# A change to a kernel

A Trainium2 kernel in Tile. Each change is traced through the code before it is run; then its result is given, and at the end why.

## The inputs

From the reference program:

~~~python
D_MODEL = 1024
BATCH = 1
SEQ = 1024
DEPTH = 2
DEC_BATCH = 8
DEC_SEQ = 16
PAST_LEN = 1024
CHUNK = 64
HEAD_DIM = 64
SB_WIDTH = D_MODEL // 2
N_SB_HEADS = SB_WIDTH // HEAD_DIM
CONV_CH = D_MODEL - SB_WIDTH
CONV_WIDTH = 31
CONV_STATE = CONV_WIDTH - 1
N_C_HEADS = D_MODEL // HEAD_DIM
C_WIDTH = N_C_HEADS * HEAD_DIM
LEFT_CHUNKS = 8
BAND_PAST = LEFT_CHUNKS * CHUNK
REL_CLIP = 128
N_REL = 2 * REL_CLIP + 1
D_FF = 4 * D_MODEL
Q_BLOCK = 128
N_AB = (DEPTH + 1) // 2
N_C = DEPTH // 2
AB_IN = 3 * SB_WIDTH + 2 * CONV_CH
C_IN = 3 * C_WIDTH
RMS_EPS = 1e-6
LN_EPS = 1e-5
kernel_name = 'hybrid_streaming_sb_conv_chunkband_step'
_drawn_inputs = setup_inputs
def setup_inputs(seed: int = 0) -> dict:
    key = jax.random.key(seed)
    ks = jax.random.split(key, 24)
    f32 = jnp.float32
    nrm = lambda k, shape, scale: jax.random.normal(k, shape, f32) * scale
    c_win = min(BAND_PAST, PAST_LEN)
    return {
        'x_prompt': nrm(ks[0], (BATCH, SEQ, D_MODEL), 1.0),
        'x_sample': nrm(ks[1], (DEC_BATCH, DEC_SEQ, D_MODEL), 1.0),
        'cache_sb_k': nrm(ks[2], (N_AB, DEC_BATCH, PAST_LEN, N_SB_HEADS, HEAD_DIM), 1.0),
        'cache_sb_v': nrm(ks[3], (N_AB, DEC_BATCH, PAST_LEN, N_SB_HEADS, HEAD_DIM), 1.0),
        'cache_conv': nrm(ks[4], (N_AB, DEC_BATCH, CONV_STATE, CONV_CH), 0.5),
        'cache_band_k': nrm(ks[5], (N_C, DEC_BATCH, c_win, N_C_HEADS, HEAD_DIM), 1.0),
        'cache_band_v': nrm(ks[6], (N_C, DEC_BATCH, c_win, N_C_HEADS, HEAD_DIM), 1.0),
        'norm_mix': 1.0 + nrm(ks[7], (DEPTH, D_MODEL), 0.02),
        'norm_ffn': 1.0 + nrm(ks[8], (DEPTH, D_MODEL), 0.02),
        'norm_final': 1.0 + nrm(ks[9], (D_MODEL,), 0.02),
        'w_in_ab': nrm(ks[10], (N_AB, D_MODEL, AB_IN), D_MODEL ** -0.5),
        'w_out_ab': nrm(ks[11], (N_AB, SB_WIDTH + CONV_CH, D_MODEL), (SB_WIDTH + CONV_CH) ** -0.5),
        'dw_w': nrm(ks[12], (N_AB, CONV_WIDTH, CONV_CH), CONV_WIDTH ** -0.5),
        'dw_b': nrm(ks[13], (N_AB, CONV_CH), 0.02),
        'conv_ln_g': 1.0 + nrm(ks[14], (N_AB, CONV_CH), 0.02),
        'conv_ln_b': nrm(ks[15], (N_AB, CONV_CH), 0.02),
        'w_in_c': nrm(ks[16], (N_C, D_MODEL, C_IN), D_MODEL ** -0.5),
        'w_out_c': nrm(ks[17], (N_C, C_WIDTH, D_MODEL), C_WIDTH ** -0.5),
        'rel_bias': nrm(ks[18], (N_C, N_C_HEADS, N_REL), 0.5),
        'w_up': nrm(ks[19], (DEPTH, D_MODEL, D_FF), D_MODEL ** -0.5),
        'w_down': nrm(ks[20], (DEPTH, D_FF, D_MODEL), D_FF ** -0.5),
    }
def setup_inputs(seed=0):
    import zlib
    import numpy as np
    out = dict(_drawn_inputs(seed))
    spreads = {}
    factors = {'norm_final': 23.077,
     'dw_b': 3.184,
     'conv_ln_g': 18.354,
     'conv_ln_b': 17.067,
     'cache_sb_k': 11.651,
     'cache_band_k': 10.507,
     'norm_ffn': 5.084,
     'rel_bias': 18.222,
     'cache_band_v': 3.116}
    for name, (base, spread) in spreads.items():
        noise = np.random.default_rng([zlib.crc32(name.encode()), seed]).standard_normal(out[name].shape)
        drawn = base * np.exp(spread * noise) if base else spread * noise
        out[name] = __import__('jax').numpy.asarray(drawn.astype(out[name].dtype))
    for name, factor in factors.items():
        out[name] = (out[name] * factor).astype(out[name].dtype)
    return out
~~~

## The kernel

This version passes the check below. Parts that the changes do not touch are left out, as marked.

~~~python
from contextlib import ExitStack
import concourse.bass as bass
import concourse.tile as tile
from concourse import mybir
from concourse.masks import make_identity
from concourse._compat import with_exitstack
F32 = mybir.dt.float32
F32R = mybir.dt.float32r
AF = mybir.ActivationFunctionType
ALU = mybir.AluOpType
PSUM = bass.MemoryType.PSUM
DRAM = bass.MemoryType.DRAM
P = 128
D = 1024
KC = 8
T = 1152
TP = 1024
TAPS = (26, 36, 38, 24)
G = 384
NG = 3
# ... lines 21 to 26 left out
UP = CW - 1 + TP
US = CW - 1 + 16
UW = UP + 8 * US
# ... lines 30 to 32 left out
NS = slice(TP, T)
# ... lines 34 to 37 left out
class Step:
    def __init__(self, pe, go, dve=0.0, name=None, after=None, lag=0.0):
        self.pe, self.go, self.dve, self.name, self.after, self.lag = pe, go, dve, name, after, lag
# ... lines 41 to 48 left out
        for n, steps in enumerate(lists):
# ... lines 50 to 82 left out
    def tile(self, shape, dtype, tag, name):
        return self.pool.tile(shape, dtype, tag=tag, name=name, bufs=self.bufs.get(tag, 1))
# ... lines 85 to 87 left out
    def tile(self, shape, dtype, tag, name):
        return self.pool.tile([P, self.n], dtype, self.tag, name)[:, :shape[1]]
@with_exitstack
def tile_trunk(ctx, tc, ins, outs):
# ... lines 92 to 97 left out
    put = nc.gpsimd.dma_start
# ... lines 99 to 104 left out
    dram = ctx.enter_context(tc.tile_pool(name="dram", bufs=1, space=DRAM))
# ... lines 106 to 114 left out
    for t, n in ((norms, "norms"), (dw, "dw"), (cvec, "cvec")):
        (nc.scalar.dma_start if n == "norms" else put)(t, ins[n])
# ... lines 117 to 120 left out
    for i in range(2):
        mv = mask1[:, i, :].rearrange("p (b t) -> p b t", t=16)
        nc.gpsimd.affine_select(mv, mv, pattern=[[-16, 4], [0, 16]], compare_op=ALU.is_ge, fill=NEG, base=0,
                                channel_multiplier=1)
        nc.gpsimd.affine_select(mv, mv, pattern=[[16, 4], [0, 16]], compare_op=ALU.is_ge, fill=NEG, base=15,
                                channel_multiplier=-1)
        if i == 0:
            nc.gpsimd.affine_select(mv, mv, pattern=[[-16, 4], [-1, 16]], compare_op=ALU.is_gt, fill=NEG, base=0,
                                    channel_multiplier=1)
    for b in range(4):
        for i in range(2):
            put(masks[32 * b + 16 * i:32 * b + 16 * i + 16, :, 64:128], mask1[16 * b:16 * b + 16])
    cat_d = [dram.tile([KC, P, T], F32, name=f"cat_d{l}") for l in range(2)]
    x_d = dram.tile([P, KC, T], F32, name="x_d")
    xm_d = [dram.tile([P, KC, T], F32, name=f"xm_d{l}") for l in range(2)]
    xr_d = [dram.tile([KC, P, T], F32, name=f"xr_d{l}") for l in range(2)]
    hb_d = [dram.tile([7, NF // 2, P, TH], F32, name=f"hb_d{l}") for l in range(2)]
    hs_d = [dram.tile([NF // 4, P, 3, 2, 2, P], F32, name=f"hs_d{l}") for l in range(2)]
    def split(hi, lo, src):
        ACT(hi, src, AF.Copy)
        return tt(lo, src, f(hi), ALU.subtract)
# ... lines 142 to 146 left out
    def load_split(src, pl, name, n=512, st=None, hl=None):
# ... lines 148 to 151 left out
        split(hl[:, 0, :n], hl[:, 1, :n], st[:, :n])
        return hl
    def load_w(src, name, ks, pl=None):
        got = {}
        for half in range(2):
            mine = [k for k in ks if k // 4 == half]
            if mine:
                lo, n = min(mine), max(mine) - min(mine) + 1
                hl = load_split(src[:, lo * P:(lo + n) * P], pl or sp, f"{name}_{half}", n * P)
                got.update({k: (hl, (k - lo) * P) for k in mine})
        return got
    def dense(ps, w, act, g, ks, per=12):
        todo = [(k, a, b) for k in ks for a, b in SPLIT]
        def some(i):
            def go():
                for n in range(i, min(i + per, len(todo))):
                    k, a, b = todo[n]
                    hl, at = w()[k]
                    mm(ps()[:, :G], hl[:, a, at:at + P], act[g][k // 4][b][:, k % 4, :], start=n == 0,
                       stop=n == len(todo) - 1)
            return go
        return [Step(min(per, len(todo) - i) * G * PASS, some(i)) for i in range(0, len(todo), per)]
    def place(c, i, dtype, name):
        return hpool.tile([P, T], dtype, tag=f"a{c}{i}", name=f"{name}_{c}{i}")
    class Part:
        def __init__(self, tiles, g, half, i, name):
            self.tiles, self.g, self.half, self.i, self.name = tiles, g, half, i, name
        def __getitem__(self, at):
# ... lines 180 to 183 left out
            return self.tiles[key][rows, self.g * G:self.g * G + G][:, cols]
# ... lines 185 to 188 left out
    def new_hs(name):
        return [[new_h(g, half, name) for half in range(2)] for g in range(NG)]
    def rstd_of(r, pl, acc, scale, eps, name, pin=lambda ins: ins, cnt=NG):
# ... lines 192 to 215 left out
    def add_square(acc, x, pl, name):
        sq = pl.tile([P, G], F32, tag="t1" if acc is not None else "acc", name=f"sq_{name}")
# ... lines 218 to 228 left out
    def chunk_steps(n, got, ahead, h, ks, evac, name, depth=1, per=12):
        steps = [Step(0.0, lambda: [ahead(n + d) for d in range(depth + 1)], 1200.0)]
        for g in range(NG):
# ... lines 232 to 237 left out
            steps.append(Step(0.0, lambda g=g, ps=ps: evac(ps(), g), 470.0))
        return steps
    def halves_steps(n, got, ahead, h, ks, evac, name):
        early, late = [Step(0.0, lambda: [ahead(n + d) for d in range(2)], 1200.0)], []
        for g in range(NG):
# ... lines 243 to 249 left out
            late += [two, Step(0.0, lambda g=g, ps=ps: evac(ps(), g), 470.0)]
        return early, late
    def chunks_steps(ns, got, ahead, h, ks, evac, name, depth=1):
        steps = [Step(0.0, lambda: [ahead(n) for n in range(ns[0], ns[-1] + depth + 1)])]
        for g in range(NG):
            for n in ns:
# ... lines 256 to 261 left out
                steps.append(Step(0.0, lambda n=n, g=g, ps=ps: evac(n, ps(), g), 470.0))
        return steps
    def expand(qs, kd, kl, q, k):
        for i in range(2):
            own = slice(64 * i, 64 * i + 64)
            oth = slice(64 - 64 * i, 128 - 64 * i)
# ... lines 268 to 273 left out
    class Cat:
        def __init__(self, layer, p, pl, direct=None):
            self.layer, self.p, self.pl, self.direct = layer, p, pl, direct
        def put(self, piece, rows, c0, n):
            if self.direct is None:
                put(cat_d[self.layer][self.p, rows, c0:c0 + n], piece[rows, :n])
                return
            at = c0
            while at < c0 + n:
                g = at // G
                m = min(c0 + n, g * G + G) - at
                hi, lo = (x[rows, self.p % 4, at - g * G:at - g * G + m] for x in self.direct[g][self.p // 4])
                split(hi, lo, piece[rows, at - c0:at - c0 + m])
                at += m
    def weigh_steps(vs, ends, wk, cat, i, t, blocks, name, scored):
# ... lines 289 to 309 left out
        def finish():
            own = slice(64 * i, 64 * i + 64)
# ... lines 312 to 315 left out
            for e in range(2):
                cols = slice(e * P, e * P + P)
                dst, rows = (piece, slice(0, 64)) if one and e == 0 else (tmp, slice(64, 128))
                ACT(dst[own, cols], av[rows, cols], AF.Identity, bias=ends()[rows, i, 2 * t + e:2 * t + e + 1])
            prior["weights"] = tt(piece[own, one:], av[0:64, one:256], tmp[own, one:], ALU.add)
            cat.put(piece, own, t * 256, 256)
# ... lines 322 to 326 left out
        def turns(gi):
            return Step(tcost(gi), lambda: turn(gi), 0.0, f"turn{name}{gi}", None if gi else scored, 4500)
# ... lines 329 to 333 left out
        return ([turns(gi) for gi in range(last + 1)]
                + [Step(sum(pcost(gi) for gi in range(last + 1)), prods, 330.0, f"out{name}", f"turn{name}{last}", lag)])
    def split_weigh_steps(vs, wk, cat, i, t, blocks, name, scored):
# ... lines 337 to 348 left out
        def turn(gi):
# ... lines 350 to 356 left out
            split(wh[:, :used], wl[:, :used], tp[:, :used])
# ... lines 358 to 367 left out
        def finish():
            own = slice(64 * i, 64 * i + 64)
# ... lines 370 to 374 left out
            cat.put(piece, own, t * 256, 256)
# ... lines 376 to 382 left out
        def turns(gi):
            return Step(tcost(gi), lambda: turn(gi), dcost(gi), f"turn{name}{gi}", None if gi else scored, 4500)
        lag = 4500 if cat.layer == 0 else 2500
        def prods(gi):
            if gi < last:
                return Step(pcost(gi), lambda: prod(gi), 0.0, None, f"turn{name}{gi}", lag)
            return Step(pcost(gi), lambda: (prod(gi), finish()), 330.0, f"out{name}", f"turn{name}{gi}", lag)
        steps = [turns(0)]
# ... lines 391 to 397 left out
    def sample_caches(layer, p, pl):
# ... lines 399 to 401 left out
        for bg in range(2):
            if layer == 0:
                for c in range(4):
                    srcs["k", bg, c] = ins["sb_k"][p, bg * 4:bg * 4 + 4, :, c * 256:(c + 1) * 256]
            else:
                srcs["k", bg, 0] = ins["band_k"][p, bg * 2:bg * 2 + 2]
        for bg in range(2):
            for c in range(4 if layer == 0 else 1):
                srcs["v", bg, c] = ins["sb_v" if layer == 0 else "band_v"][p, bg, :, c * wide:(c + 1) * wide]
# ... lines 411 to 426 left out
    def sample_steps(layer, p, bg, s, wk, load, soft, cs):
# ... lines 428 to 433 left out
        def queries():
            for i in range(2):
                own = slice(64 * i, 64 * i + 64)
                src = s["qn"][own, bg * 64:bg * 64 + 64].rearrange("p (b q) -> p b q", q=16)
                ACT(qb[own].rearrange("p (b h q) -> p b h q", h=2, q=16)[:, :, i], src, AF.Copy)
        def keys(c):
# ... lines 440 to 443 left out
            for b in range(4):
                own = slice(32 * b, 32 * b + 32)
# ... lines 446 to 465 left out
        def prod(k4):
# ... lines 467 to 469 left out
            for j in range(4):
                v = load("v", bg, (4 * k4 + j) // nv)
                for b in range(4):
                    own = slice(32 * b, 32 * b + 32)
# ... lines 474 to 484 left out
        return ([Step(100.0, queries, 0.0, f"q{name}")]
                + [Step(1300.0 * nz / nk, lambda c=c: keys(c), 0.0, None, f"q{name}", 3000) for c in range(nk)],
                [Step(215.0, new_keys, 2700.0 if layer == 0 else 1600.0, f"new{name}")],
                [Step(436.0 if k4 else 545.0, lambda k4=k4: turn(k4), 0.0, f"st{name}{k4}", f"new{name}",
                      6000 if layer == 0 else 4000) for k4 in range(nz)],
                [Step(2000.0, lambda k4=k4: prod(k4), 0.0, f"o{name}{k4}", f"st{name}{k4}", 1200) for k4 in range(nz)]
                + [Step(109.0, spread, 240.0, None, f"o{name}{nz - 1}", 1200)])
# ... lines 492 to 496 left out
    def sample_out(cat, wk, p):
        box = {}
        def cs(bg, tq):
            if bg == 0:
                box["t"] = wk.tile([P, P], F32, tag="cs", name=f"cs{cat.layer}{p}")
            for i in range(2):
                own = slice(64 * i, 64 * i + 64)
                dst = box["t"][own, bg * 64:bg * 64 + 64].rearrange("p (b q) -> p b q", q=16)
                nc.vector.tensor_copy(dst, tq[own, 0:P].rearrange("p (b h q) -> p b h q", h=2, q=16)[:, :, i])
            if bg == 1:
                cat.put(box["t"], slice(0, P), TP, P)
        return cs
    def pipeline(jobs, carry):
        steps = []
        for first, second, tail in jobs:
            h = (len(carry) + 1) // 2
            steps += [first] + carry[:h] + [second] + carry[h:]
            carry = tail
        return steps, carry
    def mixer0():
        with ExitStack() as st:
            ep = Bufs(st.enter_context(pool("early0")), sg=3, kp=2)
            cp = Bufs(st.enter_context(pool("cache0")), ct=3)
            qb = ep.tile([P, P], F32, "qb", "qb0")
            nc.gpsimd.memset(qb, 0.0)
            maskd = ep.tile([P, P], F32R, "maskd", "maskd")
            unit = ep.tile([P, P], F32R, "unit", "unit")
            rp = Bufs(st.enter_context(pool("rstd0")), rv=4)
            pp = Bufs(st.enter_context(pool("pair0")), ve=2)
            wk = Bufs(st.enter_context(pool("work0")), wt=4, wts=1, cat=2)
            S = {"qb": qb}
            order = []
            for e in (0, 1):
                order += [16 + e, 12 + e]
            for p in range(4):
                mine = [p, 4 + p, 8 + p]
                if 1 <= p < 3:
                    mine[1:1] = [16 + p + 1, 12 + p + 1]
                order += mine
            ks = range(KC)
            got, ahead = weights_ahead([(ins["w_in_ab"][n], ks) for n in order], "wi")
            at = {n: i for i, n in enumerate(order)}
# ... lines 539 to 545 stand in the diff
                if g == 0:
                    assert c < 2 or tapped[c - 2] == CW
                    us[c] = cv.tile([P, UW], F32, "u", f"u{c}")
                    nc.gpsimd.memset(us[c][:, 0:CW - 1], 0.0)
                    dma(us[c][:, UP:].rearrange("p (b t) -> p b t", t=US)[:, :, 0:CW - 1], ins["conv_in"][:, c])
                for dst, src, r in u_parts(c, ps, g):
                    if g == 2:
                        ACT(dst, src, AF.Sigmoid)
                        continue
                    tt(dst, src, r, ALU.mult)
                    ACT(dst, dst, AF.Sigmoid)
                    tt(dst, dst, r, ALU.mult)
            def u_parts(c, ps, g):
                n = G if g < 2 else TP - 2 * G
                o = CW - 1 + g * G
                parts = [(us[c][:, o:o + n], ps[:, :n], rstd[g][:, :n])]
                if g == 2:
                    parts.append((us[c][:, UP:].rearrange("p (b t) -> p b t", t=US)[:, :, CW - 1:],
                                  ps[:, n:G].rearrange("p (b t) -> p b t", t=16), None))
                return parts
            def value(c, ps, g):
                for dst, src, _ in u_parts(c, ps, g):
                    tt(dst, src, dst, ALU.mult)
                if g == 2:
                    put(outs["conv_p"][c], us[c][:, TP:UP])
                    put(outs["conv_s"][c], us[c][:, UP:].rearrange("p (b t) -> p b t", t=US)[:, :, 16:])
            def tap(c, j):
                if j == 0:
                    ys[c] = cv.tile([P, T], F32, "y", f"y{c}")
                u, y = us[c], ys[c]
                wj = dw[:, c, j:j + 1]
                pairs = ((y[:, 0:TP], u[:, j:j + TP]),
                         (y[:, TP:].rearrange("p (b t) -> p b t", t=16),
                          u[:, UP:].rearrange("p (b t) -> p b t", t=US)[:, :, j:j + 16]))
                with tc.issue_after(prior["weights"].ins) if prior else ExitStack():
                    for dst, src in pairs:
                        if j == 0:
                            nc.vector.tensor_scalar(dst, src, wj, cvec[:, 0, c:c + 1], ALU.mult, ALU.add)
# ... lines 584 to 589 stand in the diff
            taps = [Step(0.0, lambda c=c, j=j: tap(c, j), 1340.0) for c in range(4) for j in range(CW)]
            def ag(c):
                return (chunk_steps(at[16 + c], got, ahead, h, ks, lambda ps, g: gate(c, ps, g), f"g{c}")
                        + chunk_steps(at[12 + c], got, ahead, h, ks, lambda ps, g: value(c, ps, g), f"a{c}"))
            def start():
                sg, kp = (ep, "sg", TP), (ep, "kp", TP + P)
                places = (((sg, 2), (sg, 2), (sg, 2), (kp, 2)),
                          ((kp, 2), ((pp, "sq", T), 3), ((pp, "sk", T), 3)),
                          (((pp, "vs", 2048), 5), ((pp, "sv", T), 3)))
                both = wk.tile([P, TP + P], F32, "sgs", "accs")
                accs.extend([both[:, :G], both[:, G:2 * G], wk.tile([P, 512], F32, "wts", "acc2")[:, :G]])
                xs = {}
                def tokens(g, i):
                    (pl, tag, w), n = places[g][i]
                    c0 = sum(m for _, m in places[g][:i])
                    t = pl.tile([P, w], F32, tag, f"x{g}{i}")[:, :n * G].rearrange("p (c t) -> p c t", c=n)
                    dma(t, ins["x"][g, :, c0:c0 + n, :])
                    xs.update({(g, c0 + c): t[:, c, :] for c in range(n)})
                def weights(n, half):
                    src = ins["w_in_ab"][order[n]][:, half * 512:half * 512 + 512]
                    st[n, half] = (src, staging(src, f"wf{n}{half}"))
                def ready(n, half):
                    src, t = st[n, half]
                    hl = None
                    if n > 1:
                        tag = ("q0", "q1", "k0", "k1")[2 * n - 4 + half]
                        hl = ep.tile([P, TP], F32R, tag, f"hf{n}{half}").rearrange("p (a t) -> p a t", a=2)
                    hl = load_split(src, sp, f"wf{n}{half}", st=t, hl=hl)
                    got.setdefault(n, {}).update({4 * half + k: (hl, k * P) for k in range(4)})
                def halves(g, half):
                    for c in range(4 * half, 4 * half + 4):
                        n0.split(xs[g, c], c, slice(g * G, g * G + G))
                def scaled():
                    for c in range(KC):
                        x = xs[2, c]
                        stt(x, x, norms[:, 0, c:c + 1], rstd[2], ALU.mult, ALU.mult)
                        split(*(t[:, c % 4, :] for t in n0.h[2][c // 4]), x)
                def squares(g):
                    for c in range(KC):
                        n0.square(xs[g, c], c, slice(g * G, g * G + G), c == 0)
# ... lines 630 to 669 left out
                n0.rows[0]()
                for n in range(3):
                    evacs[n](ps[n, 0], 0)
                ready(3, 0)
                ready(3, 1)
                sums(1, 1)
                squares(1)
                for n in (3, 2):
                    sums(n, 3 - n)
                evacs[3](ps[3, 0], 0)
                n0.rows[1]()
                squares(2)
                for n in range(3):
                    evacs[n](ps[n, 1], 1)
                sums(3, 1)
                n0.rows[2]()
                scaled()
                evacs[3](ps[3, 1], 1)
                sums(0, 2)
                sums(1, 2)
                ahead(4)
                sums(2, 2)
                for n in range(3):
                    evacs[n](ps[n, 2], 2)
                sums(3, 2)
                evacs[3](ps[3, 2], 2)
                tri = wk.tile([P, P], F32, "wn", "tri")
                nc.gpsimd.memset(tri, 0.0)
                nc.gpsimd.affine_select(tri, tri, pattern=[[-1, P]], compare_op=ALU.is_gt, fill=NEG, base=0,
                                        channel_multiplier=1)
                nc.vector.tensor_copy(maskd, tri)
                nc.vector.tensor_copy(unit, ident)
            def proj(p):
                steps = []
                for n, tag in enumerate(("sq", "sk", "sv")):
                    def evac(ps, g, n=n, tag=tag):
                        if g == 0:
                            S[tag, p] = pp.tile([P, T], F32, tag, f"{tag}0{p}")
                        if g < 2:
# ... lines 709 to 716 stand in the diff
                q, k = S["sq", p], S["sk", p]
                expand(qs, kd, kl, q, k)
                S["qn"] = pp.tile([P, P], F32, "qn", f"qn0{p}")
                S["kn"] = pp.tile([P, P], F32, "kn", f"kn0{p}")
                ACT(S["qn"], q[:, TP:], AF.Copy, scale=0.125)
                ACT(S["kn"], k[:, TP:], AF.Copy)
            def differences(p):
                v = S["sv", p]
                ends = S["ends", p] = pp.tile([P, 2, 8], F32, "ve", f"ve{p}")
                for i in range(2):
                    for rows in (slice(0, 64), slice(64, 128)):
                        ACT(ends[rows, i], v[64 * i:64 * i + 64, P - 1:TP:P], AF.Copy)
                tt(v[:, 1:TP][:, ::-1], v[:, 0:TP - 1][:, ::-1], v[:, 1:TP][:, ::-1], ALU.subtract)
                ACT(v[:, 0:1], v[:, 0:1], AF.Copy, scale=-1.0)
            def expand_v(p, g):
                v = S["sv", p]
                if g == 0:
                    differences(p)
                tp = bank(f"vt0{p}{g}")
                for i in range(3):
                    c = (3 * g + i) * P
                    nc.tensor.transpose(tp[:, i * P:(i + 1) * P], v[:, c:c + P], ident)
                n = 3 if g < 2 else 2
                ACT(vs[:, 3 * g:3 * g + n], tp[:, :n * P].rearrange("p (j h d) -> p j h d", j=n, h=2), AF.Copy)
                if g == 2:
                    S["vn"] = pp.tile([P, P], F32, "vn", f"vn0{p}")
                    ACT(S["vn"], tp[:, 2 * P:3 * P], AF.Copy)
            def stick(keep, n):
                if n < 512:
                    nc.vector.tensor_tensor_scan(keep[:, 0:n][:, ::-1], keep[:, 0:n][:, ::-1],
                                                 ones[:, 0:1].to_broadcast([P, n]), 1.0, ALU.mult, ALU.mult)
                    return
                even, odd = keep[:, 0:n:2], keep[:, 1:n:2]
                nc.vector.tensor_tensor_scan(even[:, ::-1], odd[:, ::-1], even[:, ::-1], 1.0, ALU.mult, ALU.mult)
                tt(odd[:, :n // 2 - 1], odd[:, :n // 2 - 1], even[:, 1:], ALU.mult)
            def attend(p, cat):
                def job(i, t):
                    ws = {}
                    def one(q):
                        n = (q + 1) * P
                        keep = ep.tile([P, TP], F32, "sg", f"sg{p}{i}{q}")
                        qc = slice(q * P, q * P + P)
# ... lines 759 to 777 left out
                    return (Step(cost(q0), lambda: one(q0), dcost(q0)),
                            Step(cost(q1), lambda: one(q1), dcost(q1), f"z{name}"),
                            weigh_steps(vs, lambda: S["ends", p], wk, cat, i, t, blocks, name, f"z{name}"))
                return [job(i, t) for i in range(2) for t in range(4)]
            def soft(bg, z, zn, s):
                tt(zn[:, 0:P], zn[:, 0:P], masks[:, 0, 64 - 64 * bg:192 - 64 * bg], ALU.add)
                w = wk.tile([P, TP + P], F32, "sgs", f"sgs{s['p']}{bg}")
                keep = ep.tile([P, TP + P], F32, "kp", f"kps{s['p']}{bg}")
                for src, c, n in ((zn, TP, P), (z[1], 512, 512), (z[0], 0, 512)):
                    ACT(w[:, c:c + n], src[:, :n], AF.Sigmoid)
                    ACT(keep[:, c:c + n], src[:, :n], AF.Sigmoid, scale=-1.0)
                stick(keep, TP + P)
                tt(w[:, 0:TP + P - 1], w[:, 0:TP + P - 1], keep[:, 1:TP + P], ALU.mult)
                s["w"] = w
            start()
            qs, kd, kl = ([ep.tile([P, TP], F32R, f"{n}{i}", f"{n}{i}") for i in range(2)] for n in "qkl")
            vs = pp.tile([P, 8, 2, HD], F32, "vs", "vs0")
            run(level(proj(0), taps[:TAPS[0]]))
            taps = taps[TAPS[0]:]
            carry, cat_t = [], None
            for p in range(4):
                S["p"] = p
                expand_qk(p)
                if p < 3:
                    fill = proj(p + 1)
                    if p < 2:
                        fill[10:10] = ag(p + 2)
                    n = TAPS[p + 1]
                    mix, now, taps = [], taps[:n], taps[n:]
                else:
                    cat_t = new_hs("cat0")
                    (first, fill), now = part_out(0, range(3), pp, cat_t), []
                    for s in taps:
                        s.pe = 900.0
                    mix = taps + conv_norm(lambda: (conv_pool.close(), Bufs(st.enter_context(pool("ln")), t1=3, yl=5))[1],
                                           cat_t)
                cat = Cat(0, p, wk, cat_t)
                jobs = attend(p, cat)
                body, left = pipeline(jobs[1:], jobs[0][2])
                steps = carry + [jobs[0][0]] + [Step(327.0, lambda p=p, g=g: expand_v(p, g)) for g in range(NG)]
                if p == 3:
# ... lines 819 to 825 stand in the diff
                    steps += carry
                cs = sample_out(cat, wk, p)
                load = sample_caches(0, p, cp)
                sample = two_samples(*(sample_steps(0, p, bg, S, wk, load, soft, cs) for bg in range(2)))
                run(level(merge(steps, sample, fill, mix), now))
            return cat_t
    def conv_norm(new_pool, cat_t):
        steps = []
        pools = []
        def norm(g):
            box = {}
            def load():
                if g == 0:
                    pools.append(new_pool())
                box["y"] = [pools[0].tile([P, G], F32, "yl", f"yl{g}{c}") for c in range(4)]
                for c in range(4):
                    put(box["y"][c], cat_d[0][4 + c, :, g * G:g * G + G])
            def centre():
                yl = box["y"]
                mu = bank(f"mu{g}")
                for c in range(4):
                    mm(mu[:, :G], ones, yl[c], start=c == 0, stop=c == 3)
                for c in range(4):
                    stt(yl[c], mu[:, :G], -1.0 / 512, yl[c], ALU.mult, ALU.add)
            def squares():
                yl, box["acc"] = box["y"], None
                for c in range(4):
                    box["acc"] = add_square(box["acc"], yl[c], pools[0], f"l{g}{c}")
            def scale():
                box["r"] = pools[0].tile([P, G], F32, "r", f"rl{g}")
                diag, box["rows"], _ = rstd_of(box["r"], pools[0], box["acc"], 1.0 / 512, LN_EPS, f"l{g}")
                diag(box["acc"])
            def out(c):
                y = box["y"][c]
                tt(y, y, box["r"], ALU.mult)
                s = pools[0].tile([P, G], F32, "t1", f"ls{g}{c}")
                gg, bb = cvec[:, 1, c:c + 1], cvec[:, 2, c:c + 1]
                ACT(s, y, AF.Sigmoid, bias=bb, scale=gg)
                ACT(y, y, AF.Identity, bias=bb, scale=gg)
                tt(y, y, s, ALU.mult)
                split(cat_t[g][1][0][:, c, :], cat_t[g][1][1][:, c, :], y)
            name = f"ln{g}"
            return ([Step(50.0, load, 0.0, f"l{name}"),
                     Step(2600.0, centre, 1900.0, f"c{name}", f"l{name}", 4000), Step(500.0, squares, 1400.0),
                     Step(700.0, scale, 1200.0, f"s{name}", f"c{name}", 5000),
                     Step(800.0, lambda: box["rows"](), 0.0, None, f"s{name}", 2500)]
                    + [Step(300.0, lambda c=c: out(c), 1500.0) for c in range(4)])
        for g in range(NG):
            steps += norm(g)
        return steps
    def ready_chunks(layer, chunks, pp, cat_t):
        steps = []
        for c in chunks:
            def go(c=c):
                cr = pp.tile([P, T], F32, "sk", f"cr{layer}{c}")
                dma(cr, cat_d[layer][c])
                for g in range(NG):
                    hi, lo = (x[:, c % 4, :] for x in cat_t[g][c // 4])
                    split(hi, lo, cr[:, g * G:g * G + G])
            steps.append(Step(300.0, go))
        return steps
    def read_back(layer, c):
# ... lines 888 to 890 left out
        dma(f(tiles[c, 1]), cat_d[layer][c])
    def split_back(cs, cat_t):
        def go(c, g):
            hi, lo = (x[:, c % 4, :] for x in cat_t[g][c // 4])
            split(hi, lo, f(lo))
        return [Step(100.0, lambda c=c, g=g: go(c, g), 550.0) for g in range(NG) for c in cs]
    def part_out(layer, ks, pp, cat_t):
        wo = ins["w_out_ab"] if layer == 0 else ins["w_out_c"]
        got, ahead = weights_ahead([(wo[fc], ks) for fc in range(KC)], f"wo{layer}a")
        steps, xo = [], {}
        def old(fc):
            if fc < KC and fc not in xo:
                xo[fc] = pp.tile([P, T], F32, ("sq", "sv")[fc % 2], f"xo{layer}{fc}")
                if layer == 0:
                    dma(xo[fc].rearrange("p (g t) -> p g t", g=NG), ins["x"][:, :, fc, :].rearrange("g p t -> p g t"))
                else:
                    dma(xo[fc], x_d[:, fc, :])
        for fc in range(KC):
            def evac(ps, g, fc=fc):
                xs = xo[fc][:, g * G:g * G + G]
                tt(xs, xs, ps[:, :G], ALU.add)
                if g == 2:
                    put(xm_d[layer][:, fc, :], xo[fc])
            steps.append(Step(0.0, lambda fc=fc: (old(fc), old(fc + 1))))
            steps += chunk_steps(fc, got, ahead, cat_t, ks, evac, f"oa{layer}{fc}", per=6)
        n = -(-len(SPLIT) * len(ks) // 6) + 1
        first = [steps[i] for i in (1, 2, 2 + n, 2 + 2 * n)]
        return first, [s for s in steps if s not in first]
    def mixer1(nx, win):
        h, rstd = nx.h, nx.r
        with ExitStack() as st:
            ep = Bufs(st.enter_context(pool("early1")), s=4, bp=2)
            cp = Bufs(st.enter_context(pool("cache1")), ct=2)
            pp = Bufs(st.enter_context(pool("pair1")))
            wk = Bufs(st.enter_context(pool("work1")), ss=1, wt=4, wts=2, cat=3, tot=4, mx0=4, mx1=4)
            qb = ep.tile([P, P], F32, "qb", "qb1")
            nc.gpsimd.memset(qb, 0.0)
            qs, kd, kl = ([ep.tile([P, TP], F32R, f"{n}{i}", f"{n}{i}") for i in range(2)] for n in "qkl")
            vs = pp.tile([P, 8, 2, 2, HD], F32R, "vs", "vs1")
            S = {"qb": qb}
            got, ahead = win
            ks = range(KC)
            def staged(p, n, ps, g):
# ... lines 934 to 940 left out
                if g == 0:
                    S[tag, p] = pp.tile([P, T], F32, tag, f"{tag}1{p}")
                tt(S[tag, p][:, g * G:g * G + G], ps[:, :G], rstd[g], ALU.mult)
                if g == 2 and n:
                    put(outs["c_k" if n == 1 else "c_v"][p], S[tag, p])
            def proj(p):
                if p == 0:
                    return (chunks_steps([0, 1], got, ahead, h, ks, lambda n, ps, g: staged(0, n, ps, g), "c")
                            + [Step(0.0, lambda: expand_qk(0))]
                            + chunk_steps(2, got, ahead, h, ks, lambda ps, g: staged(0, 2, ps, g), "c02"))
                steps = []
                for n in range(3):
                    def evac(ps, g, n=n):
                        staged(p, n, ps, g)
                    if (p, n) == (7, 2):
                        early, late = halves_steps(23, got, ahead, h, ks, evac, "c72")
                        late[-1].name = "p72"
                        S["late"] = late
# ... lines 959 to 963 left out
            def expand_qk(p):
                q, k = S["sq", p], S["sk", p]
                expand(qs, kd, kl, q, k)
                S["qn"] = pp.tile([P, P], F32, "qn", f"qn1{p}")
                S["kn"] = pp.tile([P, P], F32, "kn", f"kn1{p}")
                ACT(S["qn"], q[:, TP:], AF.Copy, scale=0.125)
                ACT(S["kn"], k[:, TP:], AF.Copy)
            def expand_v(p, g):
                v = S["sv", p]
# ... lines 973 to 977 left out
                tv = tp[:, :G].rearrange("p (j h d) -> p j h d", j=3, h=2)
                dst = vs[:, 3 * g:3 * g + n]
                split(dst[:, :, :, 0, :], dst[:, :, :, 1, :], tv[:, :n])
                if g == 2:
                    S["vn"] = pp.tile([P, P], F32, "vn", f"vn1{p}")
                    ACT(S["vn"], tp[:, 2 * P:3 * P], AF.Copy)
# ... lines 984 to 993 left out
            def biases(p):
                bs = S["bs", p] = wk.tile([P, 704], F32, "bs", f"bs{p}")
# ... lines 996 to 1000 left out
            def bias_p(p, i):
                bp = ep.tile([P, 640], F32, "bp", f"bp{p}{i}")
# ... lines 1003 to 1005 left out
                S["bp", p, i] = bp
            def attend(p, cat):
                def job(i, t):
                    ws = {}
                    def one(q):
# ... lines 1011 to 1013 left out
                        s = ep.tile([P, 640], F32, "s", f"s{p}{i}{q}")
                        pieces = []
                        qc = slice(q * P, q * P + P)
                        for c, m in ((0, n),) if n <= 512 else ((0, 384), (384, 256)):
                            z = bank(f"zc{p}{i}{q}{c}")
                            kc = slice(k0 + c, k0 + c + m)
                            mm(z[:, :m], qs[i][:, qc], kd[i][:, kc], start=True, stop=False)
                            mm(z[:, :m], qs[i][:, qc], kl[i][:, kc], start=False, stop=True)
                            pieces.append((z[:, :m], S["bp", p, i][:, b0 + c:b0 + c + m], c, m))
# ... lines 1023 to 1030 left out
                    return (Step(cost(q0), lambda: one(q0), 1100.0), Step(cost(q1), lambda: one(q1), 1100.0, f"z{name}"),
# ... lines 1032 to 1040 left out
            carry, cat_t = [], None
            for p in range(8):
                S["p"] = p
                if p == 6:
                    cat_t = new_hs("cat1")
                cat = Cat(1, p, wk, cat_t if p == 7 else None)
# ... lines 1047 to 1050 left out
                turned = [Step(327.0, lambda p=p, g=g: expand_v(p, g)) for g in range(NG)]
                steps = carry + [jobs[0][0]] + turned + [jobs[0][1]] + body
                if p == 7:
                    turned[0].after, turned[0].lag, turned[-1].name = "p72", 2000.0, "v7"
                    steps = (carry + [Step(0.0, lambda: read_back(1, 6), 0.0, "back")] + [*jobs[0][:2]] + turned + body)
                carry = left
                cs = sample_out(cat, wk, p)
                sample = [Step(0.0, lambda p=p: biases(p))]
                load = sample_caches(1, p, cp)
                sample += two_samples(*(sample_steps(1, p, bg, S, wk, load, soft, cs) for bg in range(2)))
                back = []
                if p < 7:
                    fill = proj(p + 1)
                else:
                    first, rest_out = part_out(1, range(3), pp, cat_t)
                    rest_out[0].after = "v7"
                    fill = S["late"] + split_back(range(3), cat_t) + first + rest_out
                    steps += carry
                    back = ([Step(0.0, lambda: [read_back(1, c) for c in range(3, 6)], 0.0, "backs", "p72")]
                            + split_back(range(3, 6), cat_t) + split_back([6], cat_t))
# ... lines 1071 to 1074 left out
                held = fill[-2:] if p < 7 else []
                mixed = merge(steps, sample, fill[:len(fill) - len(held)], back)
# ... lines 1077 to 1079 left out
            return cat_t
# ... lines 1081 to 1083 left out
        def tile(self, shape, dtype, tag, name):
            self.n += 1
            return self.places[(self.n - 1) % len(self.places)]
    def rest(layer, ks, cat, rst, mp, then, soon=None):
        name = f"m{layer}"
        def own(tag, dtype, n=T):
# ... lines 1090 to 1092 left out
        two_raw = own("xr", F32, 2 * T)
        spare = [two_raw[:, :T], two_raw[:, T:], own("xr2", F32), own("xr3", F32)]
        few = [own(f"hl{n}", F32R, 1024) for n in range(2)]
        third = own("th", F32R)
        temps = own("tm", F32, 2 * T)
        small = own("sm", F32R, 2 * P)
        low = [own(f"lo{n}", F32R) for n in range(3)]
# ... lines 1100 to 1126 left out
        nx = Next(2 * layer + 1, rst, Turns([extra[:, g * G:g * G + G] for g in range(NG)]), name)
# ... lines 1128 to 1132 left out
        def combine(c):
            x1, x2 = x[c], x[c + 4]
            w1, w2 = (norms[:, 2 * layer + 1, k:k + 1] for k in (c, c + 4))
            one, two = slice(0, TH), slice(TH, TP)
            d, t3, t2, t4 = (temps[:, n * TH:n * TH + TH] for n in range(4))
            sd = temps[:, 4 * TH:4 * TH + P]
            def halves(key, src, w):
                hi, lo = sample_combo(key, c) if key in ("s1", "s2", "sd") else (combo(key, c)[:, i] for i in range(2))
                if w is None:
                    split(hi, lo, src)
                else:
                    ACT(hi, src, AF.Copy, scale=w)
                    stt(lo, src, w, f(hi), ALU.mult, ALU.subtract)
# ... lines 1146 to 1159 left out
        def evac(n, ps, g):
            fc = order[n]
            xs = x[fc][:, g * G:g * G + G]
            tt(xs, xs, ps[:, :G], ALU.add)
            nx.square(xs, fc, slice(g * G, g * G + G), n == 0, add=nc.gpsimd.tensor_tensor)
            if g == NG - 1:
                put(xr_d[layer][fc], x[fc])
# ... lines 1167 to 1194 left out
        def seven(i, e):
# ... lines 1196 to 1234 left out
            else:
                split(parts[0], parts[1], src)
# ... lines 1237 to 1253 left out
        def put_pair(k, u, src):
            put(hb_d[layer][k, 2 * u:2 * u + 2].rearrange("m p t -> p m t"), src.rearrange("p (m t) -> p m t", m=2))
# ... lines 1256 to 1258 left out
        def sample_rows(u):
            if u < NU - 1:
                t = own("tm", F32R, 2 * T)
# ... lines 1262 to 1267 left out
        def sample_hidden(u):
# ... lines 1269 to 1276 left out
            split(hl[:, :, 0], hl[:, :, 1], y4)
            put(hs_d[layer][u, :, 0:2].rearrange("p e m a t -> p (e m a t)"), f(both))
            tt(d, y[:, 256:512], y[:, 0:256], ALU.subtract)
            hl = diff.rearrange("p (n a t) -> p n a t", n=2, a=2)
            split(hl[:, :, 0], hl[:, :, 1], d.rearrange("p (n t) -> p n t", n=2))
            put(hs_d[layer][u, :, 2].rearrange("p m a t -> p (m a t)"), f(diff))
        def units(u):
# ... lines 1284 to 1293 left out
            def sample(k):
# ... lines 1295 to 1297 left out
                if u not in samples:
                    samples[u] = bank(f"us{name}{u}")
# ... lines 1300 to 1394 left out
        NJ = NF // 2
# ... lines 1396 to 1417 left out
        def load_b(i):
            k, n, j = todos[i]
            if not braw:
                t = own("xr", F32, 2 * T)
                braw.extend(t[:, q * TH:q * TH + TH] for q in range(4))
                places[1] = f_r(t[:, 4 * TH:])
            cols = slice(0, TH) if n is None else slice(n * TQ, n * TQ + TQ)
            bs[i] = braw[i % 4][:, :cols.stop - cols.start]
            fetch(bs[i], hb_d[layer][k, j][:, cols])
        def temp_again():
            if "t" not in again:
                again["t"] = own("tm", F32R, 2 * T)
# ... lines 1430 to 1445 left out
        def split_b(i):
# ... lines 1447 to 1454 left out
            pinned(split(t[:, 0], t[:, 1], bs[i]))
# ... lines 1456 to 1494 left out
        for i, (k, n, j) in enumerate(todos):
            hi, lo = (i - 2, i - 2) if k in (3, 5) else (i - 3, i - 2)
            before = hi - 2
            if layer == 1 and k == 5:
                lo = 5 * NJ + 2 * j if j < 8 else i - 1 - (NJ - 1 - j)
                hi, before = lo - 1, lo - 4
# ... lines 1501 to 1503 left out
            at(max(hi, -1), 2, weights_hi, i)
            at(max(i - 2, -1), 3, split_b, i)
            at(max(lo, -1), 4, weights_lo, i)
# ... lines 1507 to 1523 left out
        def products(i, m):
            k, n, j = todos[i]
            first = k in heads and j == 0
            b, (w, _) = bs[i], ws[i]
            if first and (m, n) not in banks:
                banks[m, n] = bank(f"pd{layer}{k}{m}{n}")
            ps = banks[m, n][:, :b.shape[2]]
            for s, (a, h) in enumerate(SPLIT):
                mm(ps, w[:, a, m * P:m * P + P], b[:, h], start=first and s == 0, stop=j == NJ - 1 and s == 2,
# ... lines 1533 to 1565 left out
        late = range(len(todos) - 3, len(todos))
        def item(i):
# ... lines 1568 to 1570 left out
            if i in late:
                if i < late[-1]:
                    return
                whole = then(x, *final[k], n, sq if n is None else sq_of)
                for m in range(4):
                    for l in late:
# ... lines 1577 to 1608 left out
    class Next:
# ... lines 1610 to 1614 left out
        def acc(self, at, n):
            if self.accs:
                return self.accs[at // G]
            if self.sums is None:
                self.sums = self.rst.tile([P, T], F32, "acc", f"acc{self.name}")
            return self.sums[:, at:at + n]
        def split(self, xs, c, cols):
            tiles = chunks.setdefault(self.name, {})
            for i in range(2):
                if (c, i) not in tiles:
                    tiles[c, i] = place(c, i, F32R, self.name)
            hi, lo = (tiles[c, i][:, cols] for i in range(2))
            nw = norms[:, self.which, c:c + 1]
            ACT(hi, xs, AF.Copy, scale=nw)
            stt(lo, xs, nw, f(hi), ALU.mult, ALU.subtract)
        def square(self, xs, c, cols, first, add=tt):
            n = cols.stop - cols.start
            acc = self.acc(cols.start, n)
            if first:
# ... lines 1634 to 1638 left out
        def end(self, g, at=None, n=G, diag=True, **how):
            if self.all is None:
                self.all = self.rst.tile([P, T], F32, "r", f"r{self.name}")
            at = g * G if at is None else at
# ... lines 1643 to 1652 left out
    with pool("mlp0") as mp_:
# ... lines 1654 to 1657 left out
        def then0(x, e, half, n, sq):
            n1.sq = sq
            cols = (slice(0, TH), slice(TH, TP), NS)[half]
            cs = range(4 * e, 4 * e + 4)
            def square(c):
                n1.square(x[c][:, cols], c, cols, c == (4 if half == 1 else 0))
                put(x_d[:, c, cols], x[c][:, cols])
            squares = [lambda c=c: square(c) for c in cs]
            splits = [lambda c=c: n1.split(x[c][:, cols], c, cols) for c in cs]
# ... lines 1667 to 1686 left out
    with pool("mlp1") as mp_:
# ... lines 1688 to 1690 left out
        def then1(x, e, half, n, sq):
# ... lines 1692 to 1694 left out
            cols = slice(at, at + (TH if n is None else TQ)) if half < 2 else NS
            tail = slice(TP - TQ, TP)
            def scaled(c):
                ACT(x[c][:, tail], x[c][:, tail], AF.Copy, scale=norms[:, 4, c:c + 1])
            def out(c, cols):
                xs = x[c][:, cols]
                stt(xs, xs, norms[:, 4, c:c + 1], fin.all[:, cols], ALU.mult, ALU.mult)
                put(outs["y"][c, :, cols if cols.start != TP else slice(TP - TQ, TP - TQ + P)], xs)
# ... lines 1703 to 1713 left out
            if e == 1:
                return (todo + [lambda: fin.end(0, 0, TH)] + [lambda c=c: scaled(c) for c in cs]
                        + [int, int, lambda: fin.run_rows(0)] + [lambda c=c: out(c, slice(TH)) for c in range(KC)])
# ... lines 1717 to 1719 left out
            def end():
# ... lines 1721 to 1723 left out
                for m, (j, h) in enumerate(((0, 1), (1, 1), (0, 0), (1, 0))):
# ... lines 1725 to 1731 left out
                    dma(outs["yt"][j, :, h * 512:h * 512 + 512], o)
# ... lines 1733 to 1735 left out
_OUTS = {"y": (8, 128, 896), "yt": (2, 128, 1024), "sb_k": (4, 128, 1152), "sb_v": (4, 128, 1152), "conv_p": (4, 128, 30),
         "conv_s": (4, 128, 8, 30), "c_k": (8, 128, 1152), "c_v": (8, 128, 1152)}
def _lay_out(i):
# ... lines 1739 to 1757 left out
    o["sb_k"] = a["cache_sb_k"][0].reshape(8, 1024, 4, 128).transpose(2, 0, 3, 1)
    o["sb_v"] = (a["cache_sb_v"][0].reshape(2, 4, 8, 128, 4, 128).transpose(4, 0, 3, 2, 1, 5)
# ... lines 1760 to 1773 left out
def kernel(**inputs):
# ... lines 1775 to 1782 left out
    outs = {k: nc.dram_tensor(f"out_{k}_dram", s, F32, kind="ExternalOutput").ap() for k, s in _OUTS.items()}
    with tile.TileContext(nc) as tc:
        tile_trunk(tc, ins, outs)
# ... lines 1786 to 1792 left out
    sk, sv, ck, cv = (tokens(r[k]) for k in ("sb_k", "sb_v", "c_k", "c_v"))
# ... lines 1794 to 1796 left out
    out += [ck[512:1024].reshape(1, 1, 512, 16, 64), cv[512:1024].reshape(1, 1, 512, 16, 64)]
    out += [sk[1024:].reshape(1, 8, 16, 8, 64), sv[1024:].reshape(1, 8, 16, 8, 64), conv_s]
    out += [ck[1024:].reshape(1, 8, 16, 16, 64), cv[1024:].reshape(1, 8, 16, 16, 64)]
    return tuple(out)
~~~

## The check

Each version is built for the chip and then run in the instruction-level simulator with its race detector on. The run must end, and the outputs must be finite and agree with the reference within bounds. A version can fail by a data race, a semaphore race, a deadlock, NaN or inf, wrong values, a read of memory that it has not written, or a refusal by the build. The simulator fills memory that was never written with NaN and refuses most reads of bytes that still belong to an earlier tile. Tile gives a tile its slot at its first write; tiles of one tag take their slots in the order in which the code first writes them, while other ready work may be reordered; a deadlock over slots is found when the kernel is built. The race detector takes semaphore waits and drains, with what follows from them, as order. Queue order serves between TensorE's matmuls and transposes, except in the row-tile case below; on another engine it does not order a compute instruction's write after an earlier compute instruction's read, whatever the distance. It also counts as data races, when nothing orders them, two engines on one PSUM bank and 32-partition quadrant, reads included; two matmuls from different row tiles of one tiling mode into one bank and quadrant; and two Pool instructions in which different Q7 cores both read or both write the same 16 partitions, the cores being counted from each operand's start partition. A wait on an engine's compute instruction covers its earlier compute instructions. Most reads of SBUF or PSUM bytes last written under another tensor's name are refused, padding included.

## Change 1, to the kernel above

~~~diff
--- before.py
+++ after.py
@@ -539,7 +539,7 @@
             accs = []
             n0 = Next(0, rp, Lent(wk, "wt", 512), "h0", accs)
             h, rstd = n0.h, n0.r
-            us, ys, tapped = {}, {}, [0] * 4
+            us, ys, tapped, crs = {}, {}, [0] * 4, {}
             conv_pool = ExitStack()
             cv = Bufs(conv_pool.enter_context(pool("conv")), u=2, y=1)
             def gate(c, ps, g):
@@ -584,6 +584,11 @@
                         else:
                             stt(src if j == CW - 1 else dst, src, wj, dst, ALU.mult, ALU.add)
                 tapped[c] += 1
+                if (c, j) == (3, 20):
+                    crs[0] = cv.tile([P, UW], F32, "u", "cr0")
+                    crs[1] = ep.tile([P, T], F32, "kp", "cr1")
+                    for n in (1, 0):
+                        put(crs[n][:, :T], cat_d[0][n])
                 if j == CW - 1:
                     put(cat_d[0][4 + c, :, 0:TP], pairs[0][1])
                     put(cat_d[0][4 + c, :, TP:].rearrange("p (b t) -> p b t", t=16), pairs[1][1])
@@ -709,8 +714,11 @@
                             tt(S[tag, p][:, g * G:g * G + G], ps[:, :G], rstd[g], ALU.mult)
                         else:
                             ACT(S[tag, p][:, g * G:], ps[:, :G], AF.Copy)
-                        if g == 2 and n:
-                            put(outs["sb_k" if n == 1 else "sb_v"][p], S[tag, p])
+                        if g == 2 and n == 1:
+                            put(outs["sb_k"][p], S[tag, p])
+                        if g and n == 2:
+                            own = slice(0, 2 * G) if g == 1 else slice(2 * G, T)
+                            put(outs["sb_v"][p][:, own], S[tag, p][:, own])
                     steps += chunk_steps(at[4 * n + p], got, ahead, h, ks, evac, f"p{p}{n}")
                 return steps
             def expand_qk(p):
@@ -819,7 +827,11 @@
                     late, = ready_chunks(0, [2], pp, cat_t)
                     late.name, late.after, late.lag = "ready", carry[-1].name, 3000.0
                     fill[0].after, fill[0].lag = "ready", 5000.0
-                    fill = ready_chunks(0, range(2), pp, cat_t) + first + [late] + fill
+                    fill = first + [late] + fill
+                    def come(c, g):
+                        hi, lo = (x[:, c, :] for x in cat_t[g][0])
+                        split(hi, lo, crs[c][:, g * G:g * G + G])
+                    steps = [Step(0.0, lambda c=c, g=g: come(c, g)) for g in range(NG) for c in range(2)] + steps
                 steps += [jobs[0][1]] + body
                 carry = left
                 if p == 3:
~~~

### Trace

1. The diff, hunk by hunk.
 - Hunk 1: adds the dict `crs` beside `us, ys, tapped`.
 - Hunk 2: in `tap`, at `(c, j) == (3, 20)`, takes `cr0` from `cv` tag "u" (`[P, UW]`, 2 slots) and `cr1` from `ep` tag "kp" (`[P, T]`, 2 slots), and fills columns `:T` of both from `cat_d[0][1]` and `cat_d[0][0]` by `put`, a Pool-queue DMA.
 - Hunk 3: the `sb_v` output goes out in two pieces, columns 0:768 at g=1 and 768:1152 at g=2; `sb_k` stays whole.
 - Hunk 4: at p=3, chunks 0 and 1 no longer go through `ready_chunks` and tag "sk"; six `come` steps at the head of `steps` split `crs` into `cat_t[g][0]`.

2. When does tap (3, 20) run? `taps` is ordered c by c with 31 each, so its index is 3*31+20 = 113. TAPS is 26+36+38+24 = 124 = 4*31. The first 26 run with `proj(0)`, then p=0 takes 36, p=1 takes 38 and p=2 takes 24. Indices 100 to 123 are in p=2, so 113 is the fourteenth of 24 there. At p=3 the list `taps` is empty. `run(...)` of p=2 comes before any p=3 step, so `crs` has both keys when `come` is called.

3. Slot of `cr0`. The "u" tiles are u0, u1, u2, u3, then cr0, over 2 slots. u3 is live at tap (3, 20); u2 must have gone. u2's last uses are tap (2, 30), which writes its result into `src`, and the `put(cat_d[0][4 + c, ...], pairs[0][1])` that follows. Both have lower tap index, 92, and are written before 113. The `conv_p` and `conv_s` puts belong to `value(2, ...)`, before its taps. So cr0 waits only on older work, its two puts on the same Pool queue included, and no later instruction is needed to free the slot.

4. Slot of `cr1`. The printed users of "kp" are the x tiles in `start` and `kps` in `soft`. Width there is TP+P = 1152 = T, so the slot is not enlarged. Each `kps` is written, scanned and read inside one call of `soft`, so whatever precedes cr1 is released by instructions written before cr1's DMA.

5. Can cr1, held until p=3, starve `kps2x`? After cr1 one slot remains. If both p=2 `soft` calls follow it, kps20 takes the remaining slot, is read by the `tt` ending `soft`, and frees it for kps21. Slots come from a free pool, not from a fixed rotation, so kps21 does not need cr1's. If one or both calls precede tap 113 it is easier. kps30 in p=3 follows `come` if `come` leads. Lines 759 to 777 are left out; the printed part of `one` takes "sg".

6. Are `cat_d[0][0]` and `[1]` complete when cr0 and cr1 read them? `cat_t` is None for p<3, so `Cat.put` writes DRAM. Chunk 0's own carry goes into p=1. The tail of chunk 1's last job is the `carry` placed first in p=2's `steps`: `steps = carry + [jobs[0][0]] + ...`. Its sample columns TP: come from `cs` at bg=1, in p=1's own `sample` list, run there. The carry tail heads p=2's list while the read is 14 of 24 taps in; `level` is left out, so the exact trip cannot be counted, but the head of one list against more than half of the other leaves a wide margin. Given that order, Tile follows the DRAM tile's write to read and makes the Pool-issued DMA wait on each store's completion.

7. Bytes and names. UW = 30+1024+30+8*46 = 1054+368 = 1422, using CW = 31 (from `TAPS` summing to 4*CW). UP is CW-1+TP = 1054, so UW = 1054+8*46 = 1422, the extra 30 in the first sum being a slip. cr0's write covers 0:1152. `come` reads g*384 to g*384+384, at most 1152, all written under cr0's or cr1's name; columns 1152:1422 are never read.

8. Does `come` precede the closing of `conv_pool`? cr0 lives in `conv_pool`, and `conv_norm`'s first step `load` runs `conv_pool.close()` and opens "ln" over that space. `mix` now starts with `load`, pe 50. The `come` steps have pe 0.0 and lead list 0 of `merge(steps, sample, fill, mix)`. The body of `merge` is left out. With placement by pe, six zero-cost steps at the front of the first list sit at position 0 and precede or tie with `load`, list 3. Once they are traced first, cr0's release depends on those reads, and the "ln" tiles on its bytes wait for it.

9. Do the readers of chunks 0 and 1 come after `come`? `first` is steps 1, 2, 2+n, 2+2n, with n = ceil(9/6)+1 = 3: one `ahead` and three products of six, k=0,1 by three SPLIT terms. They read `cat_t[g][0]` chunks 0 and 1. Formerly `ready_chunks` stood ahead of them in one list; now `come` is in list 0 and `first` in list 2. The same position argument holds: zero pe at the head of the earlier list. The later rest of `fill` still waits on "ready" from `late`, which covers chunk 2.

10. `come` itself. `split(hi, lo, src)` is ACT Copy into the f32r high part, then `tt` subtract on f32 SBUF operands; index `x[:, c, :]` equals the old `c % 4` for c = 0, 1, and `cat_t[g][0]` is the old `c // 4`. Values are the same as `ready_chunks` gave. The slots are first written early in p=3; earlier readers, products of `proj(3)`, were all in p=2's `fill` and stand ahead in the PE queue, so ACT's wait there ends.

11. `sb_v`. At g=1, g0 and g1 have been written by `tt`, so 0:768 is ready. At g=2 the ACT copy writes 768:1152, then the second piece goes. n=0 makes no put. `differences` later rewrites v in place; that is a write after the two DMAs' reads, which Tile orders by their semaphores. The pieces cover 1152 columns without overlap.

12. Pool queue. The added puts can wait for "kp" and "u" slots; those are freed by ACT, DVE and earlier DMAs of steps 3 and 4, none behind them on Pool. Waiting on the DMAs is by full completion count, which the Trainium skill's DMA page gives as the point where data has landed. No PSUM bank is added.

13. Weighing. Nothing certain was found. The riskiest new access is `come`'s read of cr0 against `conv_pool.close()`, with `first`'s products next to it; the line that closes it is `steps = [Step(0.0, lambda c=c, g=g: come(c, g)) ...] + steps`, resting on the unseen `merge` placing by pe. The forecast is a pass, with an out-of-order trace and a refused read as the residual risk.

Verdict before the run: it passes the check (chance of passing: 80 in 100).

### Result

The version passed the check.

## Why change 1 passed

A near version produced NaN or inf:

~~~text
NonfiniteError: cat_d0_109 has 49152 nan elements, 33.33333333333333%
~~~

From that version to this one:

~~~diff
--- before.py
+++ after.py
@@ -585,5 +585,5 @@
                             stt(src if j == CW - 1 else dst, src, wj, dst, ALU.mult, ALU.add)
                 tapped[c] += 1
-                if (c, j) == (3, 4):
+                if (c, j) == (3, 20):
                     crs[0] = cv.tile([P, UW], F32, "u", "cr0")
                     crs[1] = ep.tile([P, T], F32, "kp", "cr1")
~~~

The easiest place to break is the early read of the attention chunks: `put(crs[n][:, :T], cat_d[0][n])` must come in the traced order after every store into `cat_d[0][1]`. Tile can order a read only behind writes already written by the code.

The guard is `if (c, j) == (3, 20)`. With `TAPS = (26, 36, 38, 24)`, taps 0 to 25 run with `proj(0)`, 26 to 61 at p=0, 62 to 99 at p=1, 100 to 123 at p=2. Tap (3, 20) is 113, the fourteenth of p=2's 24. By then p=1's `run` is over, and the last job's tail stands at the head of `steps = carry + [jobs[0][0]] + ...`.

The near version's tap (3, 4) is 97, the 36th of p=1's 38, before that carry runs at all. The message's 49152 elements are one third of 128 x 1152, or 128 x 384: one whole chunk read with a third unwritten. Likely this is chunk 1: its 128 sample columns (16384) plus two pieces of 64 x 256 (32768).

The rule comes from the check: never-written memory holds NaN. The bodies of `level` and `merge` are left out, so the margin inside p=2 is settled by the run.

On a chip. No chip run of this version is shown, and a pass in the simulator leaves that open.

The trace in hindsight. The forecast was right. Step 6 decided it: it set the head of p=2's list against the fourteenth tap, and the near version failed on what that step examined, stores into `cat_d[0]` not yet made. Step 13 ranked `conv_pool.close()` as the riskier place; the near run shows the chunk read was delicate too. Step 6 rested on the left-out `level`, steps 8 and 9 on `merge`, step 10 on the left-out `new_h` for which tiles `cat_t` replaces. The pass settles the order of `come` before `first`, and, at the build, the slots of "u" and "kp".

To carry over. When a read back of a DRAM tile is hung on a step of another list, count which run that step falls in and whether every store to the chunk read, the carried tail included, is written by the code before it.
